# A change to a kernel

A Trainium2 kernel in raw Bass. Each change is traced through the code before it is run; then its result is given, and at the end why.

## The inputs

From the reference program:

~~~python
D_MODEL = 2048
BATCH = 1
SEQ = 256
DEPTH = 2
N_EVEN = (DEPTH + 1) // 2
N_ODD = DEPTH // 2
A_HEAD_DIM = 64
A_HEADS = D_MODEL // 128
A_KV_HEADS = A_HEADS // 8
A_WIDTH = A_HEADS * A_HEAD_DIM
A_KV_WIDTH = A_KV_HEADS * A_HEAD_DIM
WINDOW = 128
A_BLOCK = 128
ROPE_THETA = 10000.0
B_HEAD_DIM = 128
B_HEADS = (D_MODEL // 2) // B_HEAD_DIM
B_WIDTH = B_HEADS * B_HEAD_DIM
B_CHUNK = 16
LB_FLOOR = 1e-30
C_HEAD_DIM = 128
C_HEADS = D_MODEL // C_HEAD_DIM
C_WIDTH = C_HEADS * C_HEAD_DIM
C_BLOCK = 128
EVEN_SPLITS = [A_WIDTH, A_KV_WIDTH, A_KV_WIDTH, A_WIDTH, B_WIDTH, B_WIDTH, B_WIDTH, B_WIDTH]
EVEN_IN = sum(EVEN_SPLITS)
EVEN_MIX = A_WIDTH + B_WIDTH
ODD_IN = 4 * C_WIDTH
EPS = 1e-6
DEPTH_2 = 1
CHUNK = 64
MIX_WIDTH = D_MODEL
SSD_HEAD_DIM = 64
SSD_INNER = MIX_WIDTH // 2
SSD_HEADS = SSD_INNER // SSD_HEAD_DIM
SSD_GROUPS = 2
SSD_STATE = 128
SSD_CONV = 4
SSD_CONV_DIM = SSD_INNER + 2 * SSD_GROUPS * SSD_STATE
FOX_HEAD_DIM = 64
Q_BLOCK = 128
PEER_HEADS = 8
def setup_inputs(seed=0):
    out = dict(first_inputs(seed))
    for name, value in second_inputs(seed + 1).items():
        if name != "x":
            out[name + "_2"] = value
    return out
def setup_inputs(seed=0):
    import zlib
    import numpy as np
    out = dict(_drawn_inputs(seed))
    spreads = {}
    factors = {'q_norm_a': 8.0,
     'k_norm_a': 8.0,
     'sinks_a': 27.459,
     'g_norm_b': 3.469,
     'ln_odd': 2.881,
     'conv_b_2': 2.722,
     'ssd_norm_w_2': 18.788,
     'ln2_w_2': 16.911,
     'lnf_w_2': 7.884,
     'ln1_w_2': 4.268}
    for name, (base, spread) in spreads.items():
        noise = np.random.default_rng([zlib.crc32(name.encode()), seed]).standard_normal(out[name].shape)
        drawn = base * np.exp(spread * noise) if base else spread * noise
        out[name] = __import__('jax').numpy.asarray(drawn.astype(out[name].dtype))
    for name, factor in factors.items():
        out[name] = (out[name] * factor).astype(out[name].dtype)
    return out
~~~

## The kernel

This version passes the check below. Parts that the changes do not touch are left out, as marked.

~~~python
from contextlib import ExitStack
import numpy as np
import concourse.bass as bass
from concourse import mybir
F32 = mybir.dt.float32
F32R = mybir.dt.float32r
U32 = mybir.dt.uint32
BF16 = mybir.dt.bfloat16
ALU = mybir.AluOpType
ACT = mybir.ActivationFunctionType
AX = mybir.AxisListType
P = 128
T = 256
MT = T // P
D = 2048
KT = D // P
NW = 512
# ... lines 18 to 21 left out
B_HEADS, B_HD = 8, 128
# ... lines 23 to 27 left out
PICKS = PE_HEADS * PE_TOP
# ... lines 29 to 40 left out
V_LN = 0
# ... lines 42 to 48 left out
def runs():
    out = []
    base = 0
    for phase, rs in (
        ("even_in", [("w_in_even", 0, 512, 2, "tok", 0), ("w_in_even", 1024, 256, 1, "tok", 2),
                     ("w_in_even", 1280, 512, 4, "silu", 3), ("w_in_even", 3328, 512, 2, "chan", 7),
                     ("w_in_even", 4352, 512, 2, "tok", 9), ("w_in_even", 5376, 512, 2, "silu", 11)]),
        ("even_out", [("w_out_even", 0, 512, 4, "res", 0)]),
# ... lines 57 to 65 stand in the diff
    ):
        for w, c0, width, n, kind, dest in rs:
            out.append(dict(phase=phase, w=w, c0=c0, width=width, n=n, kind=kind, dest=dest, base=base))
            base += n
    return out
RUNS = runs()
# ... lines 72 to 76 left out
NORMED = ("even_in", "odd_in", "two_in", "peer_q")
# ... lines 78 to 80 left out
def first_tile(phase):
    return min(r["base"] for r in RUNS if r["phase"] == phase)
# ... lines 83 to 87 left out
A_TURN = A_PREPARE + 2 * A_PREPARE_STEPS - 2
# ... lines 89 to 101 stand in the diff
SCORES_OUT_AT = 8 * (Q_TILE + 1) + 6
TOP_FIRST = 8 * (Q_TILE + 1) + 7
ATTEND_STEPS = 16 + 3
# ... lines 105 to 110 stand in the diff
    return k if r == 0 and 0 <= k < steps else None
def over_tiles(eng, phase, body):
    for r in [r for r in RUNS if r["phase"] == phase]:
# ... lines 114 to 131 left out
def two_blocks(nc, a, out):
    ctx = ExitStack()
    with ctx:
        def sb(name, shape, dt=F32):
            return ctx.enter_context(nc.sbuf_tensor(name, shape, dt))
        def sem(name):
            return ctx.enter_context(nc.semaphore(name))
        with ExitStack() as layers:
            def layer_sb(name, shape, dt=F32):
                return layers.enter_context(nc.sbuf_tensor(name, shape, dt))
            HH = layer_sb("HH", [P, KT, T], F32R)
            HL = layer_sb("HL", [P, KT, T], F32R)
            WH = layer_sb("WH", [P, 8, NW], F32R)
            RAW = layer_sb("RAW", [P, 4, 2048])
            WL = layer_sb("WL", [P, 8, NW], F32R)
        VROW = sb("VROW", [P, ROWS_EACH, D])
        UROW = sb("UROW", [P, ROWS_EACH, D])
        XR = sb("XR", [P, MT, D])
        with ExitStack() as rounded:
            def rounded_sb(name, n, dt=F32R):
                return rounded.enter_context(nc.sbuf_tensor(name, [P, n], dt))
            rounded_sb("BEFORE_LFL1", 4 * 1024 + 896, F32)
            LFL1 = rounded_sb("LFL1", P)
            rounded_sb("BEFORE_MSR", 8 * 1024, F32)
            MSR = rounded_sb("MSR", 1280)
            rounded_sb("BEFORE_LFT", 1024, F32)
            LFT2 = rounded_sb("LFT2", 2 * P)
            rounded_sb("BEFORE_LFL0", 512 + 2944, F32)
            LFL0 = rounded_sb("LFL0", P)
        BIG = sb("BIG", [P, 16, 1024])
        WORK = sb("WORK", [P, 4096])
        YB = sb("YB", [P, 2, T])
        ID = sb("ID", [P, P])
        LE = sb("LE", [P, P])
        GT = sb("GT", [P, P])
        ONES = sb("ONES", [P, P])
        NTRI = sb("NTRI", [P, P])
# ... lines 169 to 171 left out
        COLS = sb("COLS", [P, V_COLS])
        ROPE = sb("ROPE", [P, 2, MT, 32])
        BC = sb("BC", [P, 208])
        SM = sb("SM", [P, 160])
        DTF = sb("DTF", [P, 2, MT, 16])
        BX = sb("BX", [P, 256])
        AMB = sb("AMB", [P, 512])
        RS = sb("RS", [P, T])
        RDIAG = sb("RDIAG", [P, MT, P])
        banks = ctx.enter_context(nc.psum_tensor("bank", [P, 8 * 512], F32))
# ... lines 182 to 188 stand in the diff
            f_score f_soft f_exp f_rcp f_pn f_pt f_ptc f_pv f_lg f_lf f_v f_e
            b_vec b_e b_lsg b_kin b_x b_logf b_ml b_lt b_lf b_ll b_ms b_es b_ex b_qe b_ke b_att b_msk b_am b_cross b_cx b_kx b_lev b_ov
# ... lines 191 to 205 left out
        LFT = LFT2[:, :].rearrange("p (b c) -> p b c", b=2)
# ... lines 207 to 213 left out
        B_EX = [WORK[:, 0:1024], BIG[:, 3, :]]
        B_KE = [WORK[:, 2048:2944], BIG[:, 4, 0:896]]
        LFL = [LFL0[:, :], LFL1[:, :]]
# ... lines 217 to 224 left out
        A_S, A_PROBS, A_PT = (two_slots(WORK[:, 2560:3328]), two_slots(WORK[:, 3328:4096]),
# ... lines 226 to 231 stand in the diff
            return BIG[:, tile0 + kt // 4, (kt % 4) * T:(kt % 4 + 1) * T]
# ... lines 233 to 237 left out
        GATE = WORK[:, 1024:1280]
# ... lines 239 to 249 left out
        def _(sp):
            def load_tile(r, i, parity, first):
                t = r["base"] + i
                w = a[r["w"]]
                src = w.rearrange("(k p) n -> p k n", p=P)
                for j in range(4):
                    if r["base"] > 0 or not first:
# ... lines 257 to 263 stand in the diff
                if ph == "peer_q":
                    sp.wait_ge(s["y_l"], 48)
                    keys = KEYS.rearrange("p (h f d) -> p h f d", h=PE_HEADS, f=2)
                    for f, name in enumerate(("peer_k1_2", "peer_k2_2")):
                        sp.dma_start(keys[:, :, f, :], a[name].rearrange("h n d -> n h d")).then_inc(s["k_in"], 16)
                over_tiles(sp, ph, load_tile)
            sp.wait_ge(s["k_t"], 4)
            sp.dma_start(LN2, a["ln2_w_2"].partition_broadcast(P)).then_inc(s["ln_in"], 16)
            sp.wait_ge(s["q_s"], 8)
            sp.dma_start(LNF, a["lnf_w_2"].partition_broadcast(P)).then_inc(s["lnf_in"], 16)
            rows = out[0].rearrange("(m p) d -> p m d", p=P)
            sp.wait_ge(s["n_x"], 2)
# ... lines 276 to 284 left out
        def _(pool):
# ... lines 286 to 350 left out
            for u in range(2 * B_HEADS):
                h, m = u // 2, u % 2
# ... lines 353 to 358 stand in the diff
                pool.tensor_tensor(ke, ex[:, 0:LEVELS, :], kk, ALU.mult).then_inc(s["b_ke"], 1)
# ... lines 360 to 363 left out
            pool.wait_ge(s["y_l"], 16)
# ... lines 365 to 421 left out
        def _(act):
            ch = Chain(act, s["act_chain"])
            link = ch.link
            pending = []
            def leave(r, i, parity, t):
                kind = r["kind"]
                if kind in ("res", "chan", "scaled", "eighth"):
                    return
                if kind == "silu":
                    act.wait_ge(s["t_scaled"], r["silu"] + i + 1)
                    x = BIG[:, r["dest"] + i, :]
# ... lines 433 to 450 stand in the diff
                for sub in range(8):
                    beside(8 * t + sub)
                    if sub == 4:
                        if not first:
# ... lines 455 to 462 stand in the diff
                    k0 = 2 * (sub % 2)
                    sl = 2 * (sub % 4)
                    act.activation(WH[:, sl:sl + 2, 0:w], raw[:, k0:k0 + 2, 0:w], ACT.Copy)\
# ... lines 466 to 476 stand in the diff
            def rms(n, scratch):
# ... lines 478 to 482 left out
                act.activation(SM[:, 20:22], SM[:, 18:20], ACT.Exp, scale=-0.5).then_inc(s["n_rstd"], 1)
            def rms_end(n):
                act.wait_ge(s["n_sum"], n)
                link(act.activation(SM[:, 18:20], SM[:, 16:18], ACT.Ln, bias=SM[:, 22:23], scale=1.0 / D))
                act.activation(SM[:, 20:22], SM[:, 18:20], ACT.Exp, scale=-0.5).then_inc(s["n_rstd"], 1)
# ... lines 488 to 501 left out
                act.wait_ge(s["tile_free"], NORM_AT[n] // 8)
                square_chunk(n, 3)
            def norm_high(n, first=0):
                for g in range(first, 8):
                    act.wait_ge(s["n_t"], 8 * n + g + 1)
                    for kk in range(2):
                        kt = 2 * g + kk
                        act.activation(HH[:, kt, :], bank[4 + g % 4][:, kk * T:(kk + 1) * T], ACT.Copy,
                                       scale=COLS[:, V_LN + 16 * n + kt:V_LN + 16 * n + kt + 1])\
                            .then_inc(s["n_h"], 1)
            def y_high(c, kt=None):
                act.wait_ge(s["y_ready"], c + 1)
                act.activation(HH[:, c % 16 if kt is None else kt, :], YB[:, c % 2, :], ACT.Copy).then_inc(s["y_h"], 1)
            def y_high_eight(c, kt, tiles):
# ... lines 516 to 521 stand in the diff
            def a_copy(g):
                act.wait_ge(s["qk_t"], g + 1)
                dst = qT[:, 2 * g:2 * g + 2, :] if g < 4 else kT[:, :, :]
# ... lines 525 to 576 left out
                    act.wait_ge(s["tile_free"], 8 + c)
# ... lines 578 to 604 left out
            def log_decays(u):
                act.wait_ge(s["b_lt"], u + 1)
                if u >= 2:
                    act.wait_ge(s["b_es"], u - 1)
                act.activation(LFT[:, u % 2, :], bank[4][:, (u % 2) * P:(u % 2 + 1) * P], ACT.Copy)\
                    .then_inc(s["b_lf"], 1)
            def scores_out(i):
                for m in range(MT):
                    act.wait_ge(s["q_s"], 2 * i + m + 1)
                    act.activation(SC[:, m, i * NW:(i + 1) * NW], bank[2 * ((Q_TILE + i) % 2) + m], ACT.Copy,
                                   scale=SM[:, 20 + m:21 + m])\
                        .then_inc(s["q_sc"], 1)
            def beside(place):
                if place == A_PREPARE:
                    act.wait_ge(s["masks"], 2)
                    act.activation(MSR[:, 1024:1152], MS[:, 6, :], ACT.Copy).then_inc(s["b_ms"], 1)
                    act.activation(MSR[:, 896:1024], GT[:, :], ACT.Copy).then_inc(s["b_ms"], 1)
                    act.activation(MSR[:, 1152:1280], LE[:, :], ACT.Copy).then_inc(s["b_ms"], 1)
                    act.wait_ge(s["b_ms"], 1)
# ... lines 624 to 629 stand in the diff
                i = step_at(place, B_GATES, 4, 6)
# ... lines 631 to 646 left out
                        act.wait_ge(s["tile_free"], t0 + j + 1)
# ... lines 648 to 668 left out
                    attend_step("a_", i, A_S, A_PROBS, A_PT, BC[:, A_SINK:A_SINK + 16])
# ... lines 670 to 675 stand in the diff
                    act.wait_ge(s["s_dt"], 1)
                    act.activation(S_AEX, BC[:, S_AL:S_AL + 16], ACT.Exp)
# ... lines 678 to 694 left out
            act.activation(COLS[:, V_CW:V_COLS], bank[0][:, V_ROWS:V_ROWS + 48], ACT.Copy).then_inc(s["cols_set"], 1)
            act.wait_ge(s["cols_set"], 1)
            norm_high(0)
            phase("even_in")
# ... lines 699 to 711 stand in the diff
                if h >= 1:
                    act.wait_ge(s["b_ss"], h)
                act.activation(BSQ, bank[5 + 2 * (h % 2)][:, 0:T], ACT.Square).then_inc(s["b_sq"], 1)
            def head_rms(h):
                act.wait_ge(s["b_ss"], h + 1)
                if h >= 1:
                    act.wait_ge(s["y_ready"], 8 + h)
                link(act.activation(BRS, bank[5 + 2 * (h % 2)][:, T:2 * T], ACT.Ln, bias=SM[:, 22:23], scale=1.0 / B_HD))
                act.activation(BRS, BRS, ACT.Exp, scale=-0.5).then_inc(s["b_rs"], 1)
            def cross(h):
                act.wait_ge(s["b_cross"], h + 1)
# ... lines 723 to 731 stand in the diff
                    head_square(head)
                if i + 2 < 2 * B_HEADS:
# ... lines 734 to 739 stand in the diff
                    head_rms(head)
# ... lines 741 to 744 left out
            for g in range(4):
                act.wait_ge(s["y_ready"], 16 + 4 * (g + 1))
                act.activation(HH[:, 4 * g:4 * g + 4, :], BIG[:, g, :].rearrange("p (b t) -> p b t", t=T), ACT.Copy)\
                    .then_inc(s["y_h"], 4)
# ... lines 749 to 839 left out
        def _(dve):
# ... lines 841 to 843 left out
            def leave(r, i, parity, t):
                if r["kind"] in ("chan", "silu", "scaled", "eighth"):
                    dve.wait_ge(s["r_set"], NORMED.index(r["phase"]) + 1)
                    dve.wait_ge(s["ws_used"], 8 * (t + 1))
                    rs = RS[:, :].unsqueeze(1).broadcast_to([P, 2, T])
                    for b in range(2):
                        dst = BIG[:, r["dest"] + i, b * 512:(b + 1) * 512].rearrange("p (c t) -> p c t", c=2)
                        ps = bank[2 * parity + b].rearrange("p (c t) -> p c t", c=2)
                        if r["kind"] in ("chan", "silu"):
                            ins = dve.tensor_tensor(dst, ps, rs, ALU.mult)
                        else:
                            by = float(C_HD if r["kind"] == "scaled" else F_HD) ** -0.5
                            ins = dve.scalar_tensor_tensor(dst, ps, by, rs, ALU.mult, ALU.mult)
                    ins.then_inc(s["t_scaled" if r["kind"] == "silu" else "tile_free"], 1)
                    return
                if r["kind"] != "res":
                    return
                dve.wait_ge(s["ws_used"], 8 * (t + 1))
                for m in range(MT):
                    x = XR[:, m, bass.ds(r["c0"] + i * NW, NW)]
                    ins = dve.tensor_tensor(x, x, bank[2 * parity + m][:, :], ALU.add)
                ins.then_inc(s["tile_free"], 1)
            def split(r, i, parity, first):
                t = r["base"] + i
                w = r["width"]
                for sub in range(8):
                    beside(8 * t + sub)
                    if sub == 4:
                        if not first:
# ... lines 873 to 878 stand in the diff
                    sl = 2 * (sub % 4)
                    dve.tensor_tensor(WL[:, sl:sl + 2, 0:w], raw[:, k0:k0 + 2, 0:w],
# ... lines 881 to 889 stand in the diff
                dve.tensor_reduce(SM[:, 16:18], SM[:, 132:140].rearrange("p (m j) -> p m j", m=2), AX.X, ALU.add)\
                    .then_inc(s["n_sum"], 1)
            def norm_low(n, first=0):
                for g in range(first, 8):
                    dve.wait_ge(s["n_h"], 16 * n + 2 * g + 2)
                    for kk in range(2):
                        kt = 2 * g + kk
                        dve.scalar_tensor_tensor(
                            HL[:, kt, :], bank[4 + g % 4][:, kk * T:(kk + 1) * T],
                            COLS[:, V_LN + 16 * n + kt:V_LN + 16 * n + kt + 1],
                            HH[:, kt, :].bitcast(F32), ALU.mult, ALU.subtract).then_inc(s["n_l"], 1)
# ... lines 901 to 909 left out
            def diagonal(n):
                dve.wait_ge(s["n_rstd"], n + 1)
# ... lines 912 to 914 left out
            def y_wait(c):
                if c >= 2:
                    dve.wait_ge(s["y_l"], c - 1)
            def y_low(c, kt=None):
                kt = c % 16 if kt is None else kt
# ... lines 920 to 925 stand in the diff
                                  HH[:, kt:kt + 8, :].bitcast(F32), ALU.subtract).then_inc(s["y_l"], 8)
                dve.wait_ge(s["y_l"], c + 8)
# ... lines 928 to 939 left out
                    dve.wait_ge(s["tile_free"], 3)
# ... lines 941 to 1091 left out
                dve.wait_ge(s["tile_free"], ODD_TILE + 13 + g)
                dve.wait_ge(s["c_out"], 4 * (g + 1))
                dve.tensor_tensor(BIG[:, g, :], BIG[:, g, :], BIG[:, 12 + g, :], ALU.mult).then_inc(s["y_ready"], 4)
# ... lines 1095 to 1138 left out
            def top_part(m, i, part):
# ... lines 1140 to 1153 left out
                if part == 6:
                    gate = dve.tensor_tensor(GATE[:, m * PICKS + 32 * i:m * PICKS + 32 * i + 32].rearrange("p (h k) -> p h k", k=16),
                                             s16[:, hs, :], s16[:, hs, 0:1].broadcast_to([P, 2, 16]), ALU.subtract)
                    gate.then_inc(s["tk_e"], 1)
# ... lines 1158 to 1162 left out
                if part == 7:
                    chosen(m, i, 1)
# ... lines 1165 to 1171 stand in the diff
                        dve.wait_ge(s["tk_iota"], 1)
# ... lines 1173 to 1197 left out
                i = step_at(place, F_FIRST + DVE_LAG, 2, ATTEND_STEPS)
# ... lines 1199 to 1205 stand in the diff
                    dve.wait_ge(s["f_e"], 1)
# ... lines 1207 to 1213 stand in the diff
                    dve.wait_ge(s["s_e"], 1)
                    link(dve.scalar_tensor_tensor(S_DT, s_dt, 0.0, S_TMP, ALU.max, ALU.add))
                    link(dve.tensor_scalar(S_AEX, S_AEX, -1.0, None, ALU.mult))
                    dve.tensor_tensor(s_dt.rearrange(two, m=2), S_DT.rearrange(two, m=2),
# ... lines 1218 to 1233 stand in the diff
                if u >= 2:
# ... lines 1235 to 1240 left out
            def masked(u):
                dve.wait_ge(s["b_att"], u + 1)
                if u >= 1:
                    dve.wait_ge(s["b_am"], u)
                if u >= 2:
                    dve.wait_ge(s["b_lev"], u - 1)
                am = B_AM[u % 2]
                dve.tensor_tensor(am, bank[2], MK[:, 0:4, :].rearrange("p l i -> p (l i)"), ALU.mult)
                dve.tensor_tensor(AMB[:, :], bank[3], MK[:, 4:8, :].rearrange("p l i -> p (l i)"), ALU.mult)\
                    .then_inc(s["b_msk"], 1)
                dve.wait_ge(s["b_msk"], u + 1)
                dve.tensor_tensor(am, am, AMB[:, :], ALU.add).then_inc(s["b_am"], 1)
            def normed(h):
# ... lines 1254 to 1256 left out
                y = YB[:, c % 2, :]
# ... lines 1258 to 1274 stand in the diff
                    y_low(8 + (i - 4) // 2)
            phase("even_out")
            phase("odd_in")
            c_gate(3)
            def c_low(g):
                dve.wait_ge(s["y_h"], 16 + 4 * (g + 1))
                dve.tensor_tensor(HL[:, 4 * g:4 * g + 4, :], BIG[:, g, :].rearrange("p (b t) -> p b t", t=T),
                                  HH[:, 4 * g:4 * g + 4, :].bitcast(F32), ALU.subtract).then_inc(s["y_l"], 4)
# ... lines 1283 to 1286 left out
            dve.wait_ge(s["tile_free"], last_tile("two_in") + 1)
# ... lines 1288 to 1412 left out
        def _(pe):
            def mm(dst, lhsT, rhs, start, stop):
                return pe.matmul(dst, lhsT, rhs, start=start, stop=stop, skip_group_check=True)
            inputs = {"even_in": ("n_l", 0), "even_out": ("y_l", 0), "odd_in": ("n_l", 16), "odd_out": ("y_l", 16),
                      "two_in": ("n_l", 32), "two_out": ("y_l", 40), "peer_q": ("n_l", 48)}
# ... lines 1418 to 1424 stand in the diff
                        pe.wait_ge(s["tile_free"], t - 1)
                    if sub == 0 and r["phase"] == "peer_q" and isinstance(i, int) and i >= 2:
                        pe.wait_ge(s["q_sc"], 2 * (i - 1))
                    if first and (r["base"] == 0 or RUNS[[x["base"] for x in RUNS].index(r["base"]) - 1]["phase"] != r["phase"]):
                        name, before = inputs[r["phase"]]
                        pe.wait_ge(s[name], before + min(2 * sub + 2, 48 - before if name == "y_l" else 16))
                    pe.wait_ge(s["wl_done"], 8 * t + sub + 1)
                    for kk in range(2):
                        kt = 2 * sub + kk
                        sl = 2 * (sub % 4) + kk
                        last = kt == KT - 1
                        if toks:
                            for m in range(MT):
                                ms = slice(m * P, (m + 1) * P)
                                dst = bank[2 * parity + m][:, 0:w]
# ... lines 1440 to 1445 stand in the diff
                                dst = bank[2 * parity + c // 2][:, (c % 2) * T:(c % 2 + 1) * T]
                                mm(dst, WH[:, sl, cs], HH[:, kt, :], kt == 0 and c % 2 == 0, False)
                                mm(dst, WH[:, sl, cs], HL[:, kt, :], False, False)
                                ins = mm(dst, WL[:, sl, cs], HH[:, kt, :], False, last)
                    ins.then_inc(s["ws_used"], 1)
            def norm_t(n, groups):
                for g in groups:
# ... lines 1453 to 1456 left out
                    for kk in range(2):
                        for m in range(MT):
                            c0 = (2 * g + kk) * P
                            ins = pe.transpose(bank[4 + g % 4][:, kk * T + m * P:kk * T + (m + 1) * P],
                                               XR[:, m, c0:c0 + P], ID[:, :])
# ... lines 1462 to 1468 stand in the diff
            qT = WORK[:, 0:2048].rearrange("p (k t) -> p k t", k=8)
            kT = WORK[:, 2048:2560].rearrange("p (k t) -> p k t", k=2)
            lg = WORK[:, 0:768].rearrange("p (b c) -> p b c", b=2)
            def a_turn(g):
                if g == 4:
                    pe.wait_ge(s["qk_c"], 1)
                for kk in range(2):
                    for m in range(MT):
                        if g < 4:
                            pair = 2 * g + kk
                            o = (pair // 4) * 1024 + m * 512 + (pair % 4) * P
                            src = q_t[:, o:o + P]
# ... lines 1481 to 1523 left out
                    pe.wait_ge(s["tile_free"], TWO_TILE + 5)
# ... lines 1525 to 1532 left out
                    pe.wait_ge(s["tile_free"], TWO_TILE + 6 + h // 8)
# ... lines 1534 to 1537 left out
            def stick_step(i):
# ... lines 1539 to 1543 left out
                        pe.wait_ge(s["tile_free"], ODD_TILE + 8)
# ... lines 1545 to 1555 left out
                if i >= 3:
                    h = i - 3
                    pe.wait_ge(s["c_w"], h + 1)
                    if h % 4 == 0:
                        pe.wait_ge(s["tile_free"], ODD_TILE + 9 + h // 4)
# ... lines 1561 to 1566 left out
            def log_decays(u):
                h, m = u // 2, u % 2
                if u >= 1:
# ... lines 1570 to 1575 stand in the diff
                pe.wait_ge(s["k_in"], 32)
# ... lines 1577 to 1580 left out
            def scores(i):
                pe.wait_ge(s["k_c"], 4)
                pe.wait_ge(s["tile_free"], Q_TILE + i + 1)
                for m in range(MT):
                    ps = bank[2 * ((Q_TILE + i) % 2) + m]
# ... lines 1586 to 1589 left out
            def beside(place):
                for n in range(1, 4):
                    i = step_at(place, NORM_AT[n] - 21, 8, 3)
                    if i is not None:
                        pe.wait_ge(s["tile_free"], NORM_AT[n] // 8 - 3 + i)
                        norm_t(n, (2 * i, 2 * i + 1))
                    if place == NORM_AT[n] + 1:
                        pe.wait_ge(s["tile_free"], NORM_AT[n] // 8)
# ... lines 1598 to 1605 left out
                if place == B_TURN:
# ... lines 1607 to 1612 stand in the diff
                if i is not None:
# ... lines 1614 to 1623 left out
                    a_turn(4)
# ... lines 1625 to 1630 stand in the diff
            pe.wait_ge(s["masks"], 1)
            pe.wait_ge(s["vec_in"], 16 * N_VEC)
            pe.transpose(bank[0][:, 0:V_ROWS], WORK[0:V_ROWS, 0:P], ID[0:V_ROWS, 0:V_ROWS])
            pe.transpose(bank[0][:, V_ROWS:V_ROWS + 48], WORK[0:48, P:2 * P], ID[0:48, 0:48]).then_inc(s["vec_t"], 1)
            pe.wait_ge(s["cols_set"], 1)
# ... lines 1636 to 1657 stand in the diff
                o = bank[5 + 2 * (h % 2)]
                pe.wait_ge(s["b_am"], u + 1)
                if m == 0 and h >= 2:
                    pe.wait_ge(s["y_ready"], 8 + h - 1)
# ... lines 1662 to 1669 left out
            def products(u):
                h, m = u // 2, u % 2
                ts = slice(m * P, (m + 1) * P)
                pe.wait_ge(s["b_qe"], u + 1)
                pe.wait_ge(s["b_ke"], u + 1)
                if u >= 1:
                    pe.wait_ge(s["b_msk"], u)
                qe = B_QE[m].rearrange(levels, l=8)
                for l in range(8):
                    dst = bank[2 + l // 4][:, (l % 4) * P:(l % 4 + 1) * P]
                    if l < LEVELS:
                        ins = mm(dst, B_KE[m][:, l * P:(l + 1) * P], qe[:, l, :], True, True)
                    else:
                        ins = mm(dst, chan(7, h)[:, ts], chan(5, h)[:, ts], True, True)
                ins.then_inc(s["b_att"], 1)
                if m == 1:
                    pe.wait_ge(s["b_kx"], h + 1)
                    if h >= 1:
                        pe.wait_ge(s["b_cx"], h)
                    mm(bank[6][:, 0:P], KX, qe[:, 7, :], True, True).then_inc(s["b_cross"], 1)
            def square_sums(h):
                pe.wait_ge(s["b_sq"], h + 1)
# ... lines 1692 to 1705 stand in the diff
                if 0 <= i - 1 < 2 * B_HEADS:
# ... lines 1707 to 1798 left out
~~~

## The check

Each version is built for the chip and then run in the instruction-level simulator with its race detector on. The run must end, and the outputs must be finite and agree with the reference within bounds. A version can fail by a data race, a semaphore race, a deadlock, NaN or inf, wrong values, a read of memory that it has not written, or a refusal by the build. The simulator fills memory that was never written with NaN and refuses most reads of bytes that still belong to an earlier tile.

## Change 1, to the kernel above

~~~diff
--- before.py
+++ after.py
@@ -57,9 +57,9 @@
         ("odd_in", [("w_in_odd", 0, 512, 4, "scaled", 0), ("w_in_odd", 2048, 512, 4, "chan", 4),
                     ("w_in_odd", 4096, 512, 4, "tok", 8), ("w_in_odd", 6144, 512, 4, "silu", 12)]),
         ("odd_out", [("w_out_odd", 0, 512, 4, "res", 0)]),
-        ("two_in", [("w_in_2", 2576, 512, 2, "eighth", 5), ("w_in_2", 5648, 16, 1, "gate", 1),
+        ("two_in", [("w_in_2", 2576, 512, 2, "eighth", 5), ("w_in_2", 2560, 48, 1, "gate", 0),
                     ("w_in_2", 3600, 512, 2, "chan", 7), ("w_in_2", 4624, 512, 2, "tok", 9),
-                    ("w_in_2", 2560, 16, 1, "gate", 0), ("w_in_2", 1024, 512, 3, "chan", 2),
+                    ("w_in_2", 1024, 512, 3, "chan", 2),
                     ("w_in_2", 0, 512, 2, "silu", 0)]),
         ("two_out", [("w_out_2", 0, 512, 4, "res", 0)]),
         ("peer_q", [("peer_wq_2", 0, 512, 4, "plain", 0)]),
@@ -89,13 +89,15 @@
 A_FIRST = A_TURN + 3
 TWO_TILE = last_tile("odd_out") + 1
 ODD_TILE = last_tile("even_out") + 1
+OUT_TILE = first_tile("even_out")
 C_FIRST = 8 * ODD_TILE + 70
 C_STEPS = C_HEADS + 3
 C_ACT_LAG, C_DVE_LAG = 2, 3
-F_GATE = 8 * TWO_TILE + 30
+G_TURN = 8 * TWO_TILE + 29
+F_GATE = 8 * TWO_TILE + 31
 F_FIRST = 8 * TWO_TILE + 47
 S_GATE = 8 * TWO_TILE + 70
-S_CONV = 8 * TWO_TILE + 86
+S_CONV = 8 * TWO_TILE + 78
 Q_TILE = last_tile("two_out") + 1
 KEYS_AT = 8 * (Q_TILE + 1)
 SCORES_AT = 8 * (Q_TILE + 1) + 1
@@ -105,6 +107,7 @@
 B_BOUNDS = A_TURN + 3
 B_GATES = 69
 B_TURN = 101
+B_LOW, B_TURN_1, B_LOW_1, B_LEVELS = 106, 108, 112, 117
 DVE_LAG, ACT_LAG = 2, 3
 def step_at(place, first, every, steps):
     k, r = divmod(place - first, every)
@@ -182,7 +185,7 @@
         bank = [banks[:, 512 * i:512 * (i + 1)] for i in range(8)]
         names = """
             const_in vec_in masks vec_t cols_set x_in lnf_in out_done eps_set act_chain dve_chain pool_chain
-            w_full0 w_full1 w_full2 w_full3 wh_done wl_done ws_used tile_free
+            w_full0 w_full1 w_full2 w_full3 w_gate0 w_gate1 w_gate2 w_gate3 g_t wh_done wl_done ws_used tile_free
             n_rstd n_sq n_sum n_x n_t n_xt n_h n_l r_diag r_row r_set t_scaled y_ready y_h y_l
             aq_ready qk_t qk_c
             a_score a_soft a_exp a_rcp a_pn a_pt a_ptc a_pv
@@ -226,6 +229,7 @@
                               two_slots(even_spare[:, 2304:3072]))
         F_S, F_PROBS, F_PT = (two_slots(WORK[:, 768:1536]), two_slots(WORK[:, 1536:2304]),
                               two_slots(WORK[:, 2304:3072]))
+        GATES_T = WORK[0:48, 3200:3456]
         C_T, C_SP, C_W = (two_slots(WORK[:, 0:768]), two_slots(WORK[:, 768:1536]), two_slots(WORK[:, 1536:2304]))
         S_AEX, S_DT, F_TMP, S_TMP = WORK[:, 3712:3728], WORK[:, 3728:3760], WORK[:, 3760:3792], WORK[:, 3792:3824]
         def chan(tile0, kt):
@@ -257,7 +261,11 @@
                         sp.wait_ge(s["wl_done"], 8 * (t - 1) + 2 * (j + 1))
                     dst = RAW[:, j, :].rearrange("p (k n) -> p k n", k=4)[:, :, 0:r["width"]]
                     c = bass.ds(r["c0"] + i * r["width"], r["width"])
-                    sp.dma_start(dst, src[:, 4 * j:4 * j + 4, c]).then_inc(s[f"w_full{j}"], 16)
+                    if r["kind"] == "gate":
+                        sp.dma_start(dst[:, :, 0:32], src[:, 4 * j:4 * j + 4, 2560:2592]).then_inc(s[f"w_gate{j}"], 16)
+                        sp.dma_start(dst[:, :, 32:48], src[:, 4 * j:4 * j + 4, 5648:5664]).then_inc(s[f"w_full{j}"], 16)
+                    else:
+                        sp.dma_start(dst, src[:, 4 * j:4 * j + 4, c]).then_inc(s[f"w_full{j}"], 16)
             for m in range(MT):
                 sp.dma_start(XR[:, m, :], a["x"][0].rearrange("(m p) d -> p m d", p=P)[:, m, :]).then_inc(s["x_in"], 16)
             for ph in PHASES:
@@ -353,6 +361,8 @@
                 pool.wait_ge(s["b_ex"], u + 1)
                 if u >= 2:
                     pool.wait_ge(s["b_att"], u - 1)
+                if u == 1:
+                    pool.wait_ge(s["y_l"], 8)
                 ex, ke = B_EX[u % 2].rearrange(levels, l=8), B_KE[u % 2].rearrange(levels, l=LEVELS)
                 k = chan(7, h)[:, m * P:(m + 1) * P]
                 kk = k.unsqueeze(1).broadcast_to([P, LEVELS, P])
@@ -433,18 +443,26 @@
                     act.activation(x, x, ACT.Silu).then_inc(s["tile_free"], 1)
                     return
                 act.wait_ge(s["ws_used"], 8 * (t + 1))
+                if kind == "gate":
+                    act.activation(GATES_T, bank[2 * parity][0:48, 0:T], ACT.Copy).then_inc(s["tile_free"], 1)
+                    return
                 if kind != "plain":
                     act.wait_ge(s["n_rstd"], NORMED.index(r["phase"]) + 1)
                 for b in range(2):
                     ps = bank[2 * parity + b]
                     rstd = SM[:, 20 + b:21 + b]
-                    if kind == "gate":
-                        ins = act.activation(DTF[:, r["dest"], b, :], ps[:, 0:16], ACT.Copy, scale=rstd)
-                    else:
-                        w = r["width"]
-                        ins = act.activation(BIG[:, r["dest"] + i, b * 512:b * 512 + w], ps[:, 0:w], ACT.Copy,
-                                             scale=rstd if kind == "tok" else 1.0)
+                    w = r["width"]
+                    ins = act.activation(BIG[:, r["dest"] + i, b * 512:b * 512 + w], ps[:, 0:w], ACT.Copy,
+                                         scale=rstd if kind == "tok" else 1.0)
                 ins.then_inc(s["tile_free"], 1)
+            def gates_out():
+                act.wait_ge(s["g_t"], 1)
+                act.wait_ge(s["n_rstd"], NORMED.index("two_in") + 1)
+                for b in range(2):
+                    for d in range(2):
+                        ins = act.activation(DTF[:, d, b, :], bank[5][:, 64 * b + 32 * d:64 * b + 32 * d + 16], ACT.Copy,
+                                             scale=SM[:, 20 + b:21 + b])
+                ins.then_inc(s["g_t"], 1)
             def split(r, i, parity, first):
                 t = r["base"] + i
                 w = r["width"]
@@ -455,8 +473,12 @@
                             leave(r, i - 1, 1 - parity, t - 1)
                         elif pending:
                             leave(*pending.pop())
+                    if t == OUT_TILE and sub < 4:
+                        continue
                     if sub % 2 == 0:
                         act.wait_ge(s[f"w_full{sub // 2}"], 16 * (t + 1))
+                        if r["kind"] == "gate":
+                            act.wait_ge(s[f"w_gate{sub // 2}"], 16)
                     if r["base"] > 0 or not first or sub >= 4:
                         act.wait_ge(s["ws_used"], 8 * t + (sub - 3))
                     raw = RAW[:, sub // 2, :].rearrange("p (k n) -> p k n", k=4)
@@ -466,11 +488,19 @@
                         .then_inc(s["wh_done"], 1)
                 if isinstance(i, int) and i == r["n"] - 1:
                     pending.append((r, i, parity, t))
+            def split_ahead(sub):
+                t = OUT_TILE
+                if sub % 2 == 0:
+                    act.wait_ge(s[f"w_full{sub // 2}"], 16 * (t + 1))
+                act.wait_ge(s["ws_used"], 8 * t + (sub - 3))
+                raw = RAW[:, sub // 2, :].rearrange("p (k n) -> p k n", k=4)
+                k0 = 2 * (sub % 2)
+                act.activation(WH[:, 2 * sub:2 * sub + 2, :], raw[:, k0:k0 + 2, :], ACT.Copy).then_inc(s["wh_done"], 1)
             def phase(name):
                 over_tiles(act, name, split)
                 if name.endswith("out"):
                     pending.pop()
-                else:
+                elif name != "even_in":
                     leave(*pending.pop())
             def fetch_ln():
                 link(act.activation(SM[:, 144:145], SM[:, 23:24], ACT.Ln))
@@ -516,6 +546,11 @@
                 act.wait_ge(s["y_ready"], c + 8)
                 act.activation(HH[:, kt:kt + 8, :], tiles.rearrange("p a (b t) -> p (a b) t", t=T), ACT.Copy)\
                     .then_inc(s["y_h"], 8)
+            def y_high_four(kt, tile):
+                act.wait_ge(s["y_ready"], 8)
+                act.wait_ge(s["ws_used"], 8 * OUT_TILE)
+                act.activation(HH[:, kt:kt + 4, :], tile.rearrange("p (b t) -> p b t", t=T), ACT.Copy)\
+                    .then_inc(s["y_h"], 4)
             big_scratch = BIG[:, 4:6, :].rearrange("p a b -> p (a b)")
             qT = WORK[:, 0:2048].rearrange("p (k t) -> p k t", k=8)
             kT = WORK[:, 2048:2560].rearrange("p (k t) -> p k t", k=2)
@@ -624,6 +659,8 @@
                     act.activation(MSR[:, 0:896], MS.rearrange("p l i -> p (l i)"), ACT.Copy).then_inc(s["b_ms"], 1)
                 if place == B_TURN + 2:
                     log_decays(0)
+                if place == B_TURN_1 + 2:
+                    log_decays(1)
                 i = step_at(place, B_BOUNDS + 1, 2, 2)
                 if i is not None:
                     bounds_step(i)
@@ -670,6 +707,8 @@
                 i = step_at(place, F_FIRST + ACT_LAG, 2, ATTEND_STEPS)
                 if i is not None:
                     attend_step("f_", i, F_S, F_PROBS, F_PT, None)
+                if place == G_TURN + 1:
+                    gates_out()
                 if place == F_GATE + 2:
                     softplus(SM[:, 96:128], F_TMP, s["f_v"], s["f_e"])
                 if place == S_GATE + 2:
@@ -699,13 +738,13 @@
             def decays(u):
                 act.wait_ge(s["b_es"], u + 1)
                 if u == 1:
-                    act.wait_ge(s["y_l"], 8)
+                    act.wait_ge(s["y_l"], 4)
                 if u >= 2:
                     act.wait_ge(s["b_qe"], u - 1)
                     act.wait_ge(s["b_ke"], u - 1)
                     act.wait_ge(s["b_kx"], u // 2)
                 for b in range(2):
-                    ins = act.activation(B_EX[u % 2][:, 512 * b:512 * (b + 1)], bank[b][:, :], ACT.Exp)
+                    ins = act.activation(B_EX[u % 2][:, 512 * b:512 * (b + 1)], bank[b if u else 2 + b][:, :], ACT.Exp)
                 ins.then_inc(s["b_ex"], 1)
             def head_square(h):
                 act.wait_ge(s["b_ov"], h + 1)
@@ -723,9 +762,9 @@
                 if h >= 1:
                     act.wait_ge(s["b_ov"], h)
                 act.activation(CX, bank[6][:, 0:P], ACT.Copy).then_inc(s["b_cx"], 1)
-            log_decays(1)
             decays(0)
-            y_high_eight(0, 0, BIG[:, 3:5, :])
+            y_high_four(0, BIG[:, 3, :])
+            y_high_four(4, BIG[:, 4, :])
             for i in range(2 * B_HEADS + 4):
                 head = (i - 3) // 2
                 if i >= 3 and i % 2 == 1 and head < B_HEADS:
@@ -734,6 +773,10 @@
                     log_decays(i + 2)
                 if i + 1 < 2 * B_HEADS:
                     decays(i + 1)
+                if i == 0:
+                    leave(*pending.pop())
+                if i in (6, 8, 10, 12):
+                    split_ahead((i - 6) // 2)
                 if i % 2 == 1 and i < 2 * B_HEADS:
                     cross(i // 2)
                 if i >= 3 and i % 2 == 1 and head < B_HEADS:
@@ -873,6 +916,8 @@
                             leave(r, i - 1, 1 - parity, t - 1)
                         elif pending:
                             leave(*pending.pop())
+                    if t == OUT_TILE and sub < 4:
+                        continue
                     dve.wait_ge(s["wh_done"], 8 * t + sub + 1)
                     raw = RAW[:, sub // 2, :].rearrange("p (k n) -> p k n", k=4)
                     k0 = 2 * (sub % 2)
@@ -881,9 +926,15 @@
                                       WH[:, sl:sl + 2, 0:w].bitcast(F32), ALU.subtract).then_inc(s["wl_done"], 1)
                 if isinstance(i, int) and i == r["n"] - 1:
                     pending.append((r, i, parity, t))
+            def split_ahead(sub):
+                dve.wait_ge(s["wh_done"], 8 * OUT_TILE + sub + 1)
+                raw = RAW[:, sub // 2, :].rearrange("p (k n) -> p k n", k=4)
+                k0 = 2 * (sub % 2)
+                dve.tensor_tensor(WL[:, 2 * sub:2 * sub + 2, :], raw[:, k0:k0 + 2, :],
+                                  WH[:, 2 * sub:2 * sub + 2, :].bitcast(F32), ALU.subtract).then_inc(s["wl_done"], 1)
             def phase(name):
                 over_tiles(dve, name, split)
-                if not name.endswith("out"):
+                if not name.endswith("out") and name != "even_in":
                     leave(*pending.pop())
             def sum_squares(n):
                 dve.wait_ge(s["n_sq"], 8 * n)
@@ -920,6 +971,10 @@
                 dve.wait_ge(s["y_h"], c + 1)
                 dve.tensor_tensor(HL[:, kt, :], YB[:, c % 2, :], HH[:, kt, :].bitcast(F32),
                                   ALU.subtract).then_inc(s["y_l"], 1)
+            def y_low_four(kt, tile):
+                dve.wait_ge(s["y_h"], kt + 4)
+                dve.tensor_tensor(HL[:, kt:kt + 4, :], tile.rearrange("p (b t) -> p b t", t=T),
+                                  HH[:, kt:kt + 4, :].bitcast(F32), ALU.subtract).then_inc(s["y_l"], 4)
             def y_low_eight(c, kt, tiles):
                 dve.wait_ge(s["y_h"], c + 8)
                 dve.tensor_tensor(HL[:, kt:kt + 8, :], tiles.rearrange("p a (b t) -> p (a b) t", t=T),
@@ -1165,7 +1220,15 @@
                     link(dve.scalar_tensor_tensor(SEL[:, 0, ps], SEL[:, 0, ps], float(PE_KEYS), SEL[:, 1, ps], ALU.mult,
                                                   ALU.add))
                     dve.tensor_copy(PICK[:, m, ps], SEL[:, 0, ps]).then_inc(s["tk_idx"], 1)
+            def decays_low(u):
+                dve.wait_ge(s["b_lf"], u + 1)
+                dve.tensor_tensor(LFL[u % 2], bank[4][:, (u % 2) * P:(u % 2 + 1) * P], LFT[:, u % 2, :].bitcast(F32),
+                                  ALU.subtract).then_inc(s["b_ll"], 1)
             def beside(place):
+                if place == B_LOW:
+                    decays_low(0)
+                if place == B_LOW_1:
+                    decays_low(1)
                 step = step_at(place, TOP_FIRST, 2, TOP_INSIDE)
                 if step is not None:
                     if step == 0:
@@ -1199,7 +1262,7 @@
                 if i is not None:
                     attend_step("f_", i, F_S, FMASK[:, :], 1.0, None, f_leave)
                 if place == F_GATE:
-                    dve.wait_ge(s["tile_free"], TWO_TILE + 3)
+                    dve.wait_ge(s["g_t"], 2)
                     link(dve.tensor_tensor(f_lf.rearrange(two, m=2), DTF[:, 1, :, :], per_head(F_FB), ALU.add))
                     dve.tensor_scalar(f_lf, f_lf, -1.0, None, ALU.mult).then_inc(s["f_v"], 1)
                 if place == F_GATE + 4:
@@ -1207,7 +1270,7 @@
                     link(dve.scalar_tensor_tensor(f_lf, f_lf, 0.0, F_TMP, ALU.max, ALU.add))
                     dve.tensor_scalar(f_lf, f_lf, -1.0, None, ALU.mult).then_inc(s["f_lf"], 1)
                 if place == S_GATE:
-                    dve.wait_ge(s["tile_free"], TWO_TILE + 8)
+                    dve.wait_ge(s["g_t"], 2)
                     dve.tensor_tensor(s_dt.rearrange(two, m=2), DTF[:, 0, :, :], per_head(S_DTB), ALU.add)\
                         .then_inc(s["s_dt"], 1)
                 if place == S_GATE + 4:
@@ -1218,16 +1281,12 @@
                                       S_AEX.unsqueeze(1).broadcast_to([P, 2, 16]), ALU.mult).then_inc(s["s_a"], 1)
                 k = step_at(place, S_CONV, 1, 12)
                 if k is not None:
-                    dve.wait_ge(s["tile_free"], TWO_TILE + 9 + k // 4)
+                    dve.wait_ge(s["tile_free"], TWO_TILE + 8 + k // 4)
                     convolve(k)
             link(dve.memset(SM[:, 22:23], EPS))
             dve.memset(SM[:, 23:24], 1.0).then_inc(s["eps_set"], 1)
             norm_low(0)
             phase("even_in")
-            def decays_low(u):
-                dve.wait_ge(s["b_lf"], u + 1)
-                dve.tensor_tensor(LFL[u % 2], bank[4][:, (u % 2) * P:(u % 2 + 1) * P], LFT[:, u % 2, :].bitcast(F32),
-                                  ALU.subtract).then_inc(s["b_ll"], 1)
             def query(u):
                 h, m = u // 2, u % 2
                 dve.wait_ge(s["b_ex"], u + 1)
@@ -1258,17 +1317,20 @@
                 link(dve.scalar_tensor_tensor(y, bank[5 + 2 * (h % 2)][:, 0:T], COLS[:, V_GN:V_GN + 1], BRS,
                                               ALU.mult, ALU.mult))
                 dve.tensor_tensor(y, y, chan(11, h), ALU.mult).then_inc(s["y_ready"], 1)
-            decays_low(0)
-            y_low_eight(0, 0, BIG[:, 3:5, :])
-            decays_low(1)
             query(0)
+            leave(*pending.pop())
+            y_low_four(0, BIG[:, 3, :])
+            y_low_four(4, BIG[:, 4, :])
+            masked(0)
             for i in range(2 * B_HEADS + 4):
                 if i + 2 < 2 * B_HEADS:
                     decays_low(i + 2)
                 if i + 1 < 2 * B_HEADS:
                     query(i + 1)
-                if i < 2 * B_HEADS:
+                if 1 <= i < 2 * B_HEADS:
                     masked(i)
+                if i in (6, 8, 10, 12):
+                    split_ahead((i - 6) // 2)
                 if i >= 3 and i % 2 == 1 and (i - 3) // 2 < B_HEADS:
                     normed((i - 3) // 2)
                 if i >= 4 and i % 2 == 0:
@@ -1418,7 +1480,7 @@
             def tile(r, i, parity, first):
                 t = r["base"] + i
                 w = r["width"]
-                toks = r["kind"] in ("tok", "res", "gate")
+                toks = r["kind"] in ("tok", "res")
                 for sub in range(8):
                     beside(8 * t + sub)
                     if sub == 0 and (r["base"] >= 2 or i >= 2):
@@ -1440,6 +1502,11 @@
                                 mm(dst, HH[:, kt, ms], WH[:, sl, 0:w], kt == 0, False)
                                 mm(dst, HL[:, kt, ms], WH[:, sl, 0:w], False, False)
                                 ins = mm(dst, HH[:, kt, ms], WL[:, sl, 0:w], False, last)
+                        elif r["kind"] == "gate":
+                            dst = bank[2 * parity][0:w, 0:T]
+                            mm(dst, WH[:, sl, 0:w], HH[:, kt, :], kt == 0, False)
+                            mm(dst, WH[:, sl, 0:w], HL[:, kt, :], False, False)
+                            ins = mm(dst, WL[:, sl, 0:w], HH[:, kt, :], False, last)
                         else:
                             for c in range(4):
                                 cs = slice(c * P, (c + 1) * P)
@@ -1462,7 +1529,7 @@
                     ins.then_inc(s["n_t"], 1)
             def phase(name):
                 over_tiles(pe, name, tile)
-                if not name.endswith("out"):
+                if not name.endswith("out") and name != "even_in":
                     pe.wait_ge(s["tile_free"], last_tile(name) + 1)
             q_t = BIG[:, 0:2, :].rearrange("p a b -> p (a b)")
             kd = WORK[:, 3584:4096].rearrange("p (m g c) -> p m g c", m=2, g=2)
@@ -1570,6 +1637,23 @@
                     pe.wait_ge(s["b_ll"], u)
                 pe.transpose(bank[4][:, m * P:(m + 1) * P], B_LOGF[:, h * T + m * P:h * T + (m + 1) * P], ID[:, :])\
                     .then_inc(s["b_lt"], 1)
+            def level_sums(u):
+                m = u % 2
+                if u == 0:
+                    pe.wait_ge(s["b_ms"], 4)
+                pe.wait_ge(s["b_ll"], u + 1)
+                if u >= 1:
+                    pe.wait_ge(s["b_ex"], u)
+                if m == 0:
+                    ends = MSR[:, 512:1024]
+                else:
+                    ends = MSR[:, 512:1536 - 256].rearrange("p (a b) -> p a b", b=256)[:, 0:3:2, :]
+                first = bank[0] if u else bank[2]
+                mm(first, LFT[:, m, :], MSR[:, 0:512], True, False)
+                mm(first, LFL[m], MSR[:, 0:512], False, True)
+                dst = bank[1].rearrange("p (a b) -> p a b", b=256) if m else bank[1] if u else bank[3]
+                mm(dst, LFT[:, m, :], ends, True, False)
+                mm(dst, LFL[m], ends, False, True).then_inc(s["b_es"], 1)
             keys = KEYS.rearrange("p (f d) -> p f d", f=16)
             keys_t = KEYS_T.rearrange("p (f d) -> p f d", f=16)
             def turn_keys():
@@ -1607,6 +1691,11 @@
                     pe.wait_ge(s["a_soft"], A_HEADS)
                     pe.wait_ge(s["b_logf"], B_HEADS)
                     log_decays(0)
+                if place == B_TURN_1:
+                    log_decays(1)
+                if place == B_LEVELS:
+                    pe.wait_ge(s["tile_free"], OUT_TILE - 1)
+                    level_sums(0)
                 if place == KEYS_AT:
                     turn_keys()
                 i = step_at(place, SCORES_AT, 8, 3)
@@ -1625,6 +1714,11 @@
                 i = step_at(place, A_FIRST, 2, ATTEND_STEPS)
                 if i is not None:
                     attend_step("a_", i, a_score, A_PROBS, A_PT, a_value, 0)
+                if place == G_TURN:
+                    pe.wait_ge(s["tile_free"], TWO_TILE + 3)
+                    for b in range(MT):
+                        ins = pe.transpose(bank[5][:, 64 * b:64 * b + 48], GATES_T[:, b * P:(b + 1) * P], ID[0:48, 0:48])
+                    ins.then_inc(s["g_t"], 1)
                 i = step_at(place, F_FIRST, 2, ATTEND_STEPS)
                 if i is not None:
                     attend_step("f_", i, f_score, F_PROBS, F_PT, f_value, 32)
@@ -1636,22 +1730,6 @@
             pe.wait_ge(s["x_in"], 32)
             norm_t(0, range(8))
             phase("even_in")
-            def level_sums(u):
-                m = u % 2
-                if u == 0:
-                    pe.wait_ge(s["b_ms"], 4)
-                pe.wait_ge(s["b_ll"], u + 1)
-                if u >= 1:
-                    pe.wait_ge(s["b_ex"], u)
-                if m == 0:
-                    ends = MSR[:, 512:1024]
-                else:
-                    ends = MSR[:, 512:1536 - 256].rearrange("p (a b) -> p a b", b=256)[:, 0:3:2, :]
-                mm(bank[0], LFT[:, m, :], MSR[:, 0:512], True, False)
-                mm(bank[0], LFL[m], MSR[:, 0:512], False, True)
-                dst = bank[1] if m == 0 else bank[1].rearrange("p (a b) -> p a b", b=256)
-                mm(dst, LFT[:, m, :], ends, True, False)
-                mm(dst, LFL[m], ends, False, True).then_inc(s["b_es"], 1)
             def values(u):
                 h, m = u // 2, u % 2
                 ts = slice(m * P, (m + 1) * P)
@@ -1692,14 +1770,14 @@
                 if h >= 1:
                     pe.wait_ge(s["b_rs"], h)
                 mm(bank[5 + 2 * (h % 2)][:, T:2 * T], ONES[:, :], BSQ, True, True).then_inc(s["b_ss"], 1)
-            log_decays(1)
-            level_sums(0)
+            products(0)
+            pe.wait_ge(s["tile_free"], OUT_TILE)
             for i in range(2 * B_HEADS + 2):
                 if i + 2 < 2 * B_HEADS:
                     log_decays(i + 2)
                 if i + 1 < 2 * B_HEADS:
                     level_sums(i + 1)
-                if i < 2 * B_HEADS:
+                if 1 <= i < 2 * B_HEADS:
                     products(i)
                 if i >= 3 and i % 2 == 1:
                     square_sums((i - 3) // 2)
~~~

### Trace

1. Hunks in order.
 - RUNS: two_in's two gate tiles become one 48-wide gate tile; 13 tiles become 12.
 - Constants: `OUT_TILE`, `G_TURN`, `F_GATE` +31, `S_CONV` +78, and `B_LOW, B_TURN_1, B_LOW_1, B_LEVELS = 106, 108, 112, 117`. `B_TURN = 101` stays.
 - Semaphores: `w_gate0..3` and `g_t` are added. `GATES_T` is WORK[0:48, 3200:3456].
 - SP: two DMAs per quarter of the gate tile.
 - Pool: at u == 1 a wait on `y_l` 8.
 - ACT: the gate leave, `gates_out`, a skip of `OUT_TILE` subs 0-3, `split_ahead`, no leave at the end of even_in, `y_high_four`, `log_decays(1)` moved to a place, and `decays(0)` reading banks 2 and 3.
 - DVE: the matching split, `decays_low(0)` and `(1)` moved into `beside`, `y_low_four`, and `query(0)`/`masked(0)` before the loop.
 - PE: the gate matmul on 48 partitions, `level_sums` moved up, `level_sums(0)` and `log_decays(1)` moved into `beside`, the G_TURN transposes into bank 5, no final `tile_free` wait in even_in, and `products(0)` before the loop.

2. Tile numbers. `runs()` starts at `base = 0` and adds n. even_in has n = 2, 1, 4, 2, 2, 2, which sums to 13, so its tiles are 0..12 and `OUT_TILE = first_tile("even_out")` is 13. The column count agrees: 1024 + 256 + 10*512 = 6400 = EVEN_IN. Then even_out is 13-16, `ODD_TILE` 17, odd_in 17-32, odd_out 33-36 and `TWO_TILE` 37. After the change two_in is 37-48.

3. Gate loads. Is every byte of the 48 columns present before the read? The first DMA writes 0:32 and raises `w_gate{j}` by 16. The second writes 32:48 and raises `w_full{j}` by 16. ACT waits for `16 * (t + 1)` on the one and 16 on the other. `w_full` still counts one load per tile. Closed.

4. Gate product and leave. Tile 39 writes `bank[2 * parity][0:w, 0:T]`, 48 partitions by 256 columns, with one start at kt == 0. ACT waits `ws_used` 320, then writes GATES_T and raises `tile_free` once. dt lands in rows 0-15 and the forget gate in rows 32-47; `gates_out` takes columns 0:16 for d = 0 and 32:48 for d = 1. This agrees with the old destinations 0 (column 2560) and 1 (column 5648).

5. G_TURN is 8*37 + 29, which is tile 40 sub 5. PE waits `tile_free` 40. ACT leaves tile 39 at its tile 40 sub 4, which needs only tile 39 finished on PE. No cycle. `g_t` reaches 1 from PE and 2 from ACT, and the ACT increment follows the wait for 1. DVE waits for 2. Closed; the other users of bank 5 between these places are in left-out lines.

6. Convolution. The three chan tiles are 44, 45, 46. `TWO_TILE + 8 + k // 4` gives 45, 46, 47. For k = 8 the relative place is 78 + 8 = 86, tile 47 sub 6; DVE leaves tile 46 at tile 47 sub 4, relative place 84. Its own wait is met. Places 78-85 now overlap the last DVE attention steps (49 to 85); `convolve` and its scratch are left out, so that overlap stays unsettled.

7. even_in places. ACT, DVE and PE each call `beside(8 * t + sub)` with sub in 0..7. For tiles 0..12 the places run 0 to 8*12 + 7 = 103. `B_TURN` = 101 is tile 12 sub 5, and ACT's `B_TURN + 2` = 103 is the last place of the phase. So `log_decays(0)` on PE and on ACT happen inside even_in.

8. Do the new places fall inside even_in? 106 = 8*13 + 2, 108 = 8*13 + 4, 112 = 8*14, 117 = 8*14 + 5. All four exceed 103 and belong to tiles 13 and 14, which are even_out tiles. Can an alternative numbering rescue them? 117 would be sub 5 of the last tile only with 15 tiles in the phase, and step 2 counts 13. The kept line `pe.wait_ge(s["tile_free"], Q_TILE + i + 1)` and the kept F_GATE arithmetic (wait for `TWO_TILE + 3`, left at relative place 28) use the same zero-based count. The body of `over_tiles` is left out, but the bodies compute `t = r["base"] + i` themselves.

9. Who raises the first `b_ll` and `b_es`?
 - `b_ll` 1 comes from `decays_low(0)`, on DVE at place 106, or from a later u in the block loop. Its old call after even_in is removed.
 - `b_es` 1 comes from `level_sums(0)`, on PE at place 117. Its old call after even_in is removed.
 Both are therefore issued only when those queues reach even_out, after the B block loop.

10. The queues after place 103.
 - PE: `phase("even_in")` ends without the last wait, then `products(0)`: `pe.wait_ge(s["b_qe"], 1)`.
 - DVE: `query(0)` first does `dve.wait_ge(s["b_ex"], u + 1)`, that is `b_ex` 1. Only after it do the tile 12 leave and `y_low_four` come.
 - ACT: `decays(0)` does `act.wait_ge(s["b_es"], 1)` before `y_high_four` and the loop.
 - PE would raise `b_es` in `level_sums`, but its queue stands at `products(0)`.

11. Can any other instruction break the chain? `b_qe` follows `query(0)`, which needs `b_ex`; the printed increment of `b_ex` is at the end of `decays`; that needs `b_es`; its printed increment is at the end of `level_sums`. PE's `level_sums(i + 1)` in the loop comes after `products(0)`. Pool's `b_ke` also waits `b_ex` 1. The cycle is PE on `b_qe`, DVE on `b_ex`, ACT on `b_es`, and back to PE. The Trainium skill's page on debugging hangs names an unsatisfiable set of semaphore waits as one usual cause.

12. Could something else fail earlier? Up to place 103 the only changes in even_in are at its end: ACT and DVE keep the last tile pending and PE drops its last wait. The split skip needs t == 13. `bank[3]` and `bank[2]` are never written by `level_sums(0)`, because it is not reached. No new access precedes the three waits. For the build, the 48-row transpose has a 48 by 48 identity and PSUM output, and `level_sums` and `decays_low` are defined before their calls. No refusal shows.

13. Remaining pieces, briefly. `split_ahead` at i = 6, 8, 10, 12 raises `wh_done` and `wl_done` to 8*13 + 1..4, matching the skipped subs. `y_l` 4 and 8 come from `y_low_four`, in an order that would fit Pool's wait for 8. None of them is reached.

14. Weighing. The cycle of steps 9-11 is met on every schedule, directly after the last even_in place, and nothing printed raises any of its semaphores first. The convolution overlap of step 6 and bank 5 sharing lie later and are only possible. The forecast is a hang: three engines waiting for ever, because `B_LEVELS` and `B_LOW` lie past the end of the phase that should hold them.

Verdict before the run: it deadlocks (chance of passing: 4 in 100).

### Result

The version deadlocked.

~~~text
DeadlockException: Deadlock detected!
simulate(): machine quiescent with 10 timeline(s) still parked — deadlock:
  Core 0: ACT waits for PE, PE waits for DVE, DVE waits for ACT.
  Core 0: ACT is stuck at I-3532 (Activation, kernel.py:747): b_es (Sem174) is 0 and must be >= 1. PE I-12560 (Matmult, kernel.py:1477) would add 1, but comes 15 instructions after I-12543, where PE is stuck; 15 more instructions would add to it.
  Core 0: PE is stuck at I-12543 (EventSemaphore, just before kernel.py:1477): b_qe (Sem176) is 0 and must be >= 1. DVE I-6717 (TensorTensor, kernel.py:1298) would add 1, but DVE is stuck at it; 15 more instructions would add to it.
  Core 0: DVE is stuck at I-6717 (TensorTensor, kernel.py:1298): b_ex (Sem175) is 0 and must be >= 1. ACT I-3533 (Activation, kernel.py:747) would add 1, but comes 1 instruction after I-3532, where ACT is stuck; 15 more instructions would add to it.
  Core 0: PL is stuck at I-753 (TensorTensor, kernel.py:369): b_ex (Sem175) is 0 and must be >= 1. ACT I-3533 (Activation, kernel.py:747) would add 1, but comes 1 instruction after I-3532, where ACT is stuck; 15 more instructions would add to it.
  Core 0: SP is stuck at I-163 (DMACopy, kernel.py:268): wl_
~~~

## Trying a fix

Steps 8 to 11 found it: `b_es`, `b_qe` and `b_ex` stay 0 because 106, 108, 112 and 117 exceed even_in's last place, 103. The calls must precede `products(0)` and `query(0)`. ACT's late tile-12 leave and an early `decays_low(1)` over BIG tile 4 are mended too.

~~~diff
--- before.py
+++ after.py
@@ -108,5 +108,4 @@
 B_GATES = 69
 B_TURN = 101
-B_LOW, B_TURN_1, B_LOW_1, B_LEVELS = 106, 108, 112, 117
 DVE_LAG, ACT_LAG = 2, 3
 def step_at(place, first, every, steps):
@@ -660,6 +659,4 @@
                 if place == B_TURN + 2:
                     log_decays(0)
-                if place == B_TURN_1 + 2:
-                    log_decays(1)
                 i = step_at(place, B_BOUNDS + 1, 2, 2)
                 if i is not None:
@@ -763,7 +760,9 @@
                     act.wait_ge(s["b_ov"], h)
                 act.activation(CX, bank[6][:, 0:P], ACT.Copy).then_inc(s["b_cx"], 1)
+            log_decays(1)
             decays(0)
             y_high_four(0, BIG[:, 3, :])
             y_high_four(4, BIG[:, 4, :])
+            leave(*pending.pop())
             for i in range(2 * B_HEADS + 4):
                 head = (i - 3) // 2
@@ -774,6 +773,4 @@
                 if i + 1 < 2 * B_HEADS:
                     decays(i + 1)
-                if i == 0:
-                    leave(*pending.pop())
                 if i in (6, 8, 10, 12):
                     split_ahead((i - 6) // 2)
@@ -1226,8 +1223,4 @@
                                   ALU.subtract).then_inc(s["b_ll"], 1)
             def beside(place):
-                if place == B_LOW:
-                    decays_low(0)
-                if place == B_LOW_1:
-                    decays_low(1)
                 step = step_at(place, TOP_FIRST, 2, TOP_INSIDE)
                 if step is not None:
@@ -1318,8 +1311,10 @@
                                               ALU.mult, ALU.mult))
                 dve.tensor_tensor(y, y, chan(11, h), ALU.mult).then_inc(s["y_ready"], 1)
+            decays_low(0)
             query(0)
             leave(*pending.pop())
             y_low_four(0, BIG[:, 3, :])
             y_low_four(4, BIG[:, 4, :])
+            decays_low(1)
             masked(0)
             for i in range(2 * B_HEADS + 4):
@@ -1692,9 +1687,4 @@
                     pe.wait_ge(s["b_logf"], B_HEADS)
                     log_decays(0)
-                if place == B_TURN_1:
-                    log_decays(1)
-                if place == B_LEVELS:
-                    pe.wait_ge(s["tile_free"], OUT_TILE - 1)
-                    level_sums(0)
                 if place == KEYS_AT:
                     turn_keys()
@@ -1771,4 +1761,7 @@
                     pe.wait_ge(s["b_rs"], h)
                 mm(bank[5 + 2 * (h % 2)][:, T:2 * T], ONES[:, :], BSQ, True, True).then_inc(s["b_ss"], 1)
+            log_decays(1)
+            pe.wait_ge(s["tile_free"], OUT_TILE - 1)
+            level_sums(0)
             products(0)
             pe.wait_ge(s["tile_free"], OUT_TILE)
~~~

`level_sums(0)` now raises `b_es` before PE waits for `b_qe`. ACT leaves tile 12 before `log_decays(2)`, so PE's wait for `tile_free` 13 can end. `decays_low(1)` follows the last read of BIG tile 4, which `LFL1` overlaps. The block sums still start before tile 12 is left. Risks are the scratch in left-out lines: the convolution at the earlier place, bank 5, and `B_QE` during the deferred copies. The run probably passes. Chance of passing: 70 in 100.

The patched version failed with a data race.

~~~text
RaceCondition: Single-core race (core 0)
WRITE(LFL1) without proper synchronization with prior op READ(BIG) which is DVE instruction #327, but this WRITE is only synchronized with DVE instructions through #322.
Prior Instruction I-6727 : DVE TensorTensor out=[dt.float32r@HL_set+1024:[[4096, 128], [1, 1024]]] in=[dt.float32@BIG_set+4096:[[16384, 128], [1, 1024]], dt.float32@HH_set+1024:[[4096, 128], [1, 1024]]] op=AluOpType.subtract  update:S[y_l]+=4
Current Instruction I-6729 : DVE TensorTensor wait:S[b_lf]>=2 out=[dt.float32r@LFL1_set:[[128, 128], [1, 128]]] in=[dt.float32@bank_set+2176:[[4096, 128], [1, 128]], dt.float32@LFT2_set+128:[[256, 128], [1, 128]]] op=AluOpType.subtract  update:S[b_ll]++1
~~~

### A second try, on top of the first

The deadlock is gone and a fault in the first try's order shows: its patch fell short. I-6727 is `y_low_four(4, BIG[:, 4, :])`, DVE #327; BIG offset 4096 with 1024 elements is 4096 to 5119. `LFL1` follows 4 * 1024 + 896 = 4992 elements, so its 128 are 4992 to 5119, inside that read. I-6729 is `decays_low(1)`, whose wait `b_lf` 2 proves DVE only through #322. Queue order alone does not count as completion. The kernel before the change had `dve.wait_ge(s["y_l"], c + 8)` inside `y_low_eight`; `y_low_four` dropped it. The two calls raise `y_l` by 4 each, so the repair must wait for 8 after the second and before the write of `LFL1`. ACT and Pool already have their waits for 4 and 8.

~~~diff
--- before.py
+++ after.py
@@ -1316,4 +1316,5 @@
             y_low_four(0, BIG[:, 3, :])
             y_low_four(4, BIG[:, 4, :])
+            dve.wait_ge(s["y_l"], 8)
             decays_low(1)
             masked(0)
~~~

Both `y_low_four` calls stand before the wait and need only `y_h` 4 and 8, which ACT raises before its loop, so `y_l` reaches 8 without a cycle. The wait orders the read of BIG tile 4 before `LFL1` is written, and later DVE scratch writes as well. The next increment of `y_l` comes from DVE after the wait. Left-out scratch in the block loop, the shifted convolution and bank 5 remain the risks. Chance of passing: 75 in 100.

The patched version passed the check.

The second run passed: the deadlock and the race are gone, and the check's order is met (not run on a chip). This cures both faults, but gives up running `decays_low(0)`, `log_decays(1)` and `level_sums(0)` beside even_in. The first try's "The calls must precede `products(0)` and `query(0)`" is too wide: `decays_low(1)` follows `query(0)`. Its "an early `decays_low(1)` over BIG tile 4 are mended too" is false: in change 1 place 112 lies past even_in, so that call was not early, and in the first try its write still raced with the read until the second try's wait. The moved ACT leave was not tested alone.

## Why change 1 failed

Two rules decide the runs.

A step moved to a numbered place is issued only when its queue reaches that place, and a queue does not pass an unmet wait; places 106 to 117 come after even_in, behind the waits of the block. Before the change `level_sums(0)` stood directly before the loop. The Trainium skill's page on hangs counts unsatisfiable semaphore waits as a cause, so a chip would hang too (not run).

A second cycle lay behind the first, from the code and not shown by a run. PE's wait for `tile_free` 13 stands before `log_decays(2)` and `level_sums(1)`, while ACT's leave at i == 0 came after its own `log_decays(2)`, which waits for `b_lt` 3. With the leave before ACT's loop it is gone.

For the race detector, a compute write on DVE over bytes that an earlier compute instruction of DVE reads needs proof that the read is complete, as the race in the first try's run showed. Before the change the end of `y_low_eight` supplied it, before `decays_low(1)`.

The trace in hindsight. The forecast was right, and steps 7, 8, 10 and 11 decided it. Step 9 is false in "`b_es` 1 comes from `level_sums(0)`": in PE's queue the first increment is `level_sums(1)` at i == 0, behind `products(0)`. Its "Both are therefore issued only when those queues reach even_out" is false of the first increments too: in DVE's queue the first of `b_ll` is `decays_low(2)` at i == 0, behind `query(0)`. Step 11 has the order for `b_es`, so the finding stands. Step 8 is false in "the kept F_GATE arithmetic": the change moves `F_GATE` from +30 to +31 and makes its wait `g_t` 2, and the wait for `TWO_TILE + 3` now stands at `G_TURN`; the count of 13 tiles does not rest on it. The trace missed the second cycle through `tile_free` 13, and that `y_low_four` lacks the `y_l` wait of `y_low_eight` although `LFL1` overlaps BIG tile 4. Step 6 left the `convolve` overlap and step 5 the other users of bank 5 open, both on left-out lines; the patched version keeps those lines and passes.

To carry over. When steps are moved to numbered places inside a phase, check that every place is at most `8 * last_tile(phase) + 7`, and that the waits between the queues form no cycle, in which the work that would end a wait stands behind a wait that cannot end first. When a helper is split or replaced, carry over its closing wait wherever a later write reuses the bytes that it read, unless another wait or an explicit drain already proves that the read is complete.
